# A change to a kernel

A Trainium2 kernel in raw Bass. Each change is traced through the code before it is run; then its result is given, and at the end why.

## The inputs

From the reference program:

~~~python
D_MODEL = 1024
BATCH = 1
SEQ = 2048
DEPTH = 1
DEC_BATCH = 1
DEC_SEQ = 64
PAST_LEN = 512
CHUNK = 64
EPS = 1e-6
GLA_HEADS = 4
GLA_DK = 64
GLA_DV = 128
GLA_KW = GLA_HEADS * GLA_DK
GLA_VW = GLA_HEADS * GLA_DV
GLA_RANK = 16
GLA_TAU = 16.0
POOL_WINDOWS = (2, 4, 8, 16)
POOL_GROUPS = 4
POOL_GW = 128
POOL_W = POOL_GROUPS * POOL_GW
POOL_BUF = 15
GDN_HEADS = 4
GDN_DK = 128
GDN_DV = 128
GDN_KW = GDN_HEADS * GDN_DK
GDN_VW = GDN_HEADS * GDN_DV
CONV_W = 4
GDN_CONV_CH = 2 * GDN_KW + GDN_VW
N_BRANCH = 3
SPLIT_SIZES = (GLA_KW, GLA_KW, GLA_VW, GLA_RANK, GLA_VW,
               POOL_W, POOL_W,
               GDN_CONV_CH, GDN_HEADS, GDN_HEADS, GDN_VW,
               N_BRANCH * D_MODEL)
D_IN = sum(SPLIT_SIZES)
kernel_name = 'hybrid_gla_pool_gdn_stream_step'
_drawn_inputs = setup_inputs
def setup_inputs(seed: int = 0) -> dict:
    key = jax.random.key(seed)
    ks = jax.random.split(key, 24)
    f32 = jnp.float32
    def nrm(k, shape, scale):
        return jax.random.normal(k, shape, f32) * scale
    dt = jnp.exp(jax.random.uniform(ks[21], (DEPTH, GDN_HEADS), f32, math.log(1e-3), math.log(1e-1)))
    return {
        'x_prompt': nrm(ks[0], (BATCH, SEQ, D_MODEL), 1.0),
        'x_sample': nrm(ks[1], (DEC_BATCH, DEC_SEQ, D_MODEL), 1.0),
        'state_gla': nrm(ks[2], (DEPTH, DEC_BATCH, GLA_HEADS, GLA_DK, GLA_DV), 0.3),
        'state_gdn': nrm(ks[3], (DEPTH, DEC_BATCH, GDN_HEADS, GDN_DK, GDN_DV), 0.1),
        'cache_gdn_conv': nrm(ks[4], (DEPTH, DEC_BATCH, CONV_W - 1, GDN_CONV_CH), 1.0),
        'cache_pool': nrm(ks[5], (DEPTH, DEC_BATCH, POOL_BUF, POOL_W), 1.0),
        'norm_pre': 1.0 + nrm(ks[6], (DEPTH, D_MODEL), 0.05),
        'w_in': nrm(ks[7], (DEPTH, D_MODEL, D_IN), D_MODEL ** -0.5),
        'gla_wf2': nrm(ks[8], (DEPTH, GLA_RANK, GLA_KW), GLA_RANK ** -0.5),
        'gla_bf': nrm(ks[9], (DEPTH, GLA_KW), 0.1),
        'gla_norm': 1.0 + nrm(ks[10], (DEPTH, GLA_VW), 0.05),
        'gla_wo': nrm(ks[11], (DEPTH, GLA_VW, D_MODEL), GLA_VW ** -0.5),
        'pool_w': nrm(ks[12], (DEPTH, POOL_GROUPS, POOL_GW, POOL_GW), POOL_GW ** -0.5),
        'pool_scale': 1.0 + nrm(ks[13], (DEPTH, POOL_W), 0.1),
        'pool_wo': nrm(ks[14], (DEPTH, POOL_W, D_MODEL), POOL_W ** -0.5),
        'gdn_conv': nrm(ks[15], (DEPTH, CONV_W, GDN_CONV_CH), CONV_W ** -0.5),
        'gdn_a_log': jnp.log(jax.random.uniform(ks[16], (DEPTH, GDN_HEADS), f32, 1.0, 16.0)),
        'gdn_dt_bias': dt + jnp.log(-jnp.expm1(-dt)),
        'gdn_norm': 1.0 + nrm(ks[17], (DEPTH, GDN_VW), 0.05),
        'gdn_wo': nrm(ks[18], (DEPTH, GDN_VW, D_MODEL), GDN_VW ** -0.5),
        'w_out': nrm(ks[19], (DEPTH, D_MODEL, D_MODEL), D_MODEL ** -0.5),
        'norm_post': 1.0 + nrm(ks[20], (DEPTH, D_MODEL), 0.05),
    }
def setup_inputs(seed=0):
    import zlib
    import numpy as np
    out = dict(_drawn_inputs(seed))
    spreads = {}
    factors = {}
    for name, (base, spread) in spreads.items():
        noise = np.random.default_rng([zlib.crc32(name.encode()), seed]).standard_normal(out[name].shape)
        drawn = base * np.exp(spread * noise) if base else spread * noise
        out[name] = jnp.asarray(drawn.astype(out[name].dtype))
    for name, factor in factors.items():
        out[name] = (out[name] * factor).astype(out[name].dtype)
    return out
~~~

## The kernel

This version passes the check below. Parts that the changes do not touch are left out, as marked.

~~~python
from contextlib import ExitStack
import concourse.bass as bass
from concourse import mybir
F32 = mybir.dt.float32
F32R = mybir.dt.float32r
ALU = mybir.AluOpType
ACT = mybir.ActivationFunctionType
P = 128
DM = 1024
KD = DM // P
NP_ = 2048
NS_ = 64
NT = NP_ + NS_
TILES = 6
TW = NT // TILES
HEADS = 4
CHUNKS = NP_ // P
EPS = 1e-6
LEVELS = 7
ROW = 2144
POOL_HALO = 15
CONV_HALO = 3
# ... lines 23 to 26 left out
M_UPPER = 0
M_NEG = M_UPPER + P
M_POS = M_NEG + P
# ... lines 30 to 37 left out
F_CONV = F_POOL + 8
# ... lines 39 to 44 stand in the diff
A_COPY = 1
# ... lines 46 to 49 left out
R_LOGF = 8
# ... lines 51 to 54 left out
R_END = 31
# ... lines 56 to 65 left out
    def add(self, semaphore):
        self.semaphores.append(semaphore)
        return semaphore
# ... lines 69 to 81 left out
def norm_phase(nc, d, hi, lo, consts):
    tiles = CHUNKS + 1
    with ExitStack() as ctx, Held(nc) as held:
        def sb(name, shape, dt=F32):
            return ctx.enter_context(nc.sbuf_tensor(name, shape, dt))
        def sem(name):
            return held.add(nc.alloc_semaphore(name))
# ... lines 89 to 96 left out
        turned = ctx.enter_context(nc.psum_tensor("turned", [P, 2, KD, P], F32))
# ... lines 98 to 104 left out
        scaled_ready = sem("scaled_ready")
# ... lines 106 to 111 stand in the diff
                sp.dma_start(consts[:, :], d["consts"]).then_inc(gain_landed, 16)
                sp.dma_start(gain[:, :], d["norm_pre"].to_broadcast([P, DM])).then_inc(gain_landed, 16)
                sp.dma_start(x_in[:, 0], d["x_prompt"][0:P, :]).then_inc(x_landed[0], 16)
                sp.dma_start(x_in[:, 1], d["x_prompt"][P:2 * P, :]).then_inc(x_landed[1], 16)
                with sp.Fori(1, CHUNKS // 2) as i:
# ... lines 117 to 123 left out
            def _(act):
                def statistics(t, i, u):
                    act.wait_ge(x_landed[u], i * 16 + 16)
                    nc.scalar.activation(squares[:, :], x_in[:, u], ACT.Square,
                                         accum_out=sums[:, u:u + 1]).then_inc(sums_ready, 1)
                    act.wait_ge(sums_ready, t + 1)
                    nc.scalar.activation(logs[:, u:u + 1], sums[:, u:u + 1], ACT.Ln, bias=eps[:, 0:1],
                                         scale=1.0 / DM).then_inc(logs_ready, 1)
# ... lines 132 to 149 stand in the diff
                def scale(t, u):
# ... lines 151 to 161 stand in the diff
                scale(1, 1)
                low(0, 0)
# ... lines 164 to 177 stand in the diff
                    pe.wait_ge(scaled_ready, t + 1)
                    for k in range(KD):
                        mm = nc.tensor.transpose(turned[:, u, k], x_scaled[:, u, k * P:(k + 1) * P], ident)
                    mm.then_inc(turned_ready, 1)
# ... lines 182 to 184 left out
                with pe.Fori(1, CHUNKS // 2) as i:
                    for u in range(2):
                        pe.wait_ge(lo_ready, i * 2 + (u - 1))
# ... lines 188 to 194 stand in the diff
        def sem(name):
            return held.add(nc.alloc_semaphore(name))
        w_raw = sb("w_raw", [P, 2, DM])
        w_hi = sb("w_hi", [P, 2, KD, P], F32R)
        w_lo = sb("w_lo", [P, 2, KD, P], F32R)
        X = sb("row_x", [P, 2, ROW])
        Y = sb("row_y", [P, 2, ROW])
        T = sb("row_t", [P, ROW])
# ... lines 203 to 211 left out
        zero = sb("zero", [P, 1])
        zeros = zero[:, 0:1].rearrange("p (a b) -> p a b", b=1).to_broadcast([P, KD, P])
        ones = consts[:, C_ONES:C_ONES + P]
        zero_set = sem("zero_set")
# ... lines 216 to 219 left out
        dense_ready = sem("dense_ready")
# ... lines 221 to 244 left out
        norm_ready = sem("norm_ready")
# ... lines 246 to 251 stand in the diff
        with nc.Block() as block:
            @block.gpsimd
            def _(pool):
                def split(i, f, p):
                    pool.wait_ge(w_landed[p], i * 16 + 16)
                    raw = w_raw[:, p].rearrange("p (k m) -> p k m", k=KD)
                    nc.gpsimd.tensor_tensor(w_hi[:, p], raw, zeros, ALU.add).then_inc(w_high, 1)
# ... lines 259 to 272 left out
            def _(pe):
                def project(f, p, own, before):
                    pe.wait_ge(w_split, f + 1)
                    for t in range(TILES):
                        if t >= 2:
# ... lines 278 to 289 stand in the diff
                    return act_free, n
# ... lines 291 to 493 left out
            def _(dve):
# ... lines 495 to 646 left out
                conv_silu(8, 1, last=True)
                conv(9, 0, 4 * 16)
                conv_silu(9, 0, last=True)
                conv(10, 1, 5 * 16)
# ... lines 651 to 661 stand in the diff
                    sp.dma_start(w_raw[:, p], d["w_in"][bass.ds(f, 1)].rearrange("a p n -> p (a n)")) \
                        .then_inc(w_landed[p], 16)
                load(0, 0, 0)
# ... lines 665 to 683 left out
                def store(dst, row, ready, count, stored):
                    sp.wait_ge(ready, count)
                    sp.dma_start(dst, row).then_inc(stored, 16)
# ... lines 687 to 694 left out
                store(feat[:, R_LOGF], T[:, 0:NT], logf_ready, 1, special_stored)
                copied(1, 1)
                copied(1, 0)
                store(feat[:, R_LOGF + 1], T[:, 0:NT], logf_ready, 2, special_stored)
                store(feat[:, R_GB], X[:, 0, 0:NT], logf_ready, 2, special_stored)
# ... lines 700 to 705 stand in the diff
                        sp.wait_ge(dve_free, i * (2 * TILES) + (2 - p) * TILES)
                        sp.dma_start(feat[:, bass.ds(i * 2 + (R_GLA_Z + 1 - p), 1)]
# ... lines 708 to 730 left out
                with sp.Fori(0, EARLY_GATES // 2 - 2) as i:
                    for p in (1, 0):
                        load_next(i * 2 + (F_GATE + 3 - p), p)
                        sp.wait_ge(act_free, i * (2 * TILES) + (A_GATE + 2 - p) * TILES)
                        sp.dma_start(gates[:, bass.ds(i * 2 + (1 - p), 1)].rearrange("p a n -> p (a n)"),
                                     Y[:, p, 0:NT]).then_inc(gate_stored[p], 16)
                for n in range(EARLY_GATES - 4, EARLY_GATES):
# ... lines 738 to 746 stand in the diff
            return ctx.enter_context(nc.sbuf_tensor(name, shape, dt))
        def bank(name, shape=(P, HEADS, P)):
# ... lines 749 to 754 stand in the diff
        decay_beta = sb("decay_beta", [P, 2, HEADS])
        g_col = sb("g_col", [P, HEADS])
# ... lines 757 to 777 stand in the diff
        F = sb("F", [P, LEVELS + 2, 2, P])
        KF = sb("KF", [P, LEVELS + 1, 2, P])
        QF = sb("QF", [P, LEVELS + 1, 2, P])
        masked = sb("masked", [P, HEADS, LEVELS, HALF])
        gla_att = sb("gla_att", [P, HEADS, P])
        gla_v = sb("gla_v", [P, HEADS, P])
# ... lines 784 to 790 stand in the diff
        x_bank = bank("x_bank")
        pair_bank = bank("pair_bank", (P, 8, HALF))
        gate_bank = bank("gate_bank", (P, 2, 512))
        ring = [bank("ring0"), bank("ring1"), bank("ring2")]
        ident = consts[:, C_IDENT:C_IDENT + P]
# ... lines 796 to 812 left out
        S = {n: held.add(nc.alloc_semaphore(n)) for n in PE_ + DVE_ + ACT_ + POOL_}
        z_ready = held.add(nc.alloc_semaphore("z_ready"))
        z_taken = held.add(nc.alloc_semaphore("z_taken"))
        xt_products = held.add(nc.alloc_semaphore("xt_products"))
        xt_updated = held.add(nc.alloc_semaphore("xt_updated"))
        x_turned = held.add(nc.alloc_semaphore("x_turned"))
        x_taken = held.add(nc.alloc_semaphore("x_taken"))
# ... lines 820 to 825 stand in the diff
        gate_stored = [held.add(nc.alloc_semaphore(f"late_gate_stored{p}")) for p in range(2)]
        in_landed = [held.add(nc.alloc_semaphore(f"in_landed{p}")) for p in range(2)]
        masks_landed = held.add(nc.alloc_semaphore("masks_landed"))
        eps_ready = held.add(nc.alloc_semaphore("eps_ready"))
        state_landed = held.add(nc.alloc_semaphore("state_landed"))
        state_stored = held.add(nc.alloc_semaphore("state_stored"))
        state_zero = held.add(nc.alloc_semaphore("state_zero"))
        out_stored = held.add(nc.alloc_semaphore("out_stored"))
        outg_stored = held.add(nc.alloc_semaphore("outg_stored"))
        feat, outs, gates = d["feat"], d["branch_out"], d["gates"]
        def now(eng, name, c):
            eng.wait_ge(S[name], c + (2 if name in EARLY else 1))
        def before(eng, name, c):
            assert name in EARLY, name
            eng.wait_ge(S[name], c + 1)
# ... lines 841 to 844 left out
        def half_of(h):
            return slice(64 * (h % 2), 64 * (h % 2) + 64)
        def levels_of(n):
            return n.bit_length() - 1
        with nc.Block() as block:
            @block.sync
# ... lines 851 to 866 stand in the diff
                    now(sp, "out_ready", c)
                    sp.dma_start(outs[:, 8:12, bass.ds(c * P, n)], out_sb[0][:, :, 0:n]).then_inc(out_stored, 16)
                sp.sem_inc(out_stored, 16)
                sp.sem_inc(outg_stored, 16)
# ... lines 871 to 891 stand in the diff
                sp.dma_start(d["new_gdn_prompt"].rearrange("h d v -> d h v"), state[:, :, :]).then_inc(state_stored, 16)
# ... lines 893 to 910 left out
            def per_chunk(eng, chunk):
                with eng.Fori(0, CHUNKS // 2) as i:
                    chunk(i * 2, i, 0, P)
                    chunk(i * 2 + 1, i, 1, P)
                chunk(CHUNKS, CHUNKS // 2, 0, NS_)
            @block.tensor
            def _(pe):
                matmul, transpose = nc.tensor.matmul, nc.tensor.transpose
                def chunk(c, i, p, n):
                    I = inputs[:, p]
                    L = levels_of(n)
# ... lines 922 to 936 stand in the diff
                    pe.wait_ge(in_landed[p], i * 16 + 16)
                    before(pe, "SSQ_taken", c)
                    transpose(ring[0][0:n, 0], I[:, R_GB, 0:n], ident).then_inc(S["gbt"], 1)
                    before(pe, "SSQg_taken", c)
# ... lines 941 to 1056 left out
                                    start=False, stop=True)
                    mm.then_inc(S["Og"], 1)
# ... lines 1059 to 1065 stand in the diff
                    now(pe, "q_dec_ready", c)
                    now(pe, "U_taken", c)
                    for h in range(HEADS):
                        matmul(ring[0][:, h, 0:n], U[0:n, h], att[0:n, h, 0:n], start=True, stop=False)
# ... lines 1070 to 1090 left out
            def _(act):
# ... lines 1092 to 1151 left out
                act.sem_inc(gate_taken, 2)
                per_chunk(act, chunk)
# ... lines 1154 to 1173 stand in the diff
                    tt(k_dec[:, :, 0:n], I[:, R_GDN_K:R_GDN_K + 4, 0:n], e_row[:, :, 0:n],
                       ALU.mult).then_inc(S["k_dec_ready"], 1)
                    now(pool, "KK_taken", c)
                    tt(M0[0:n, :, 0:n], M[0:n, :, 0:n], over_heads(masks[0:n, M_LOW:M_LOW + n]),
                       ALU.mult).then_inc(S["M0_ready"], 1)
# ... lines 1179 to 1184 stand in the diff
                    for b in range(2):
                        last = tt(QF[:, :, b, 0:n], q[:, :, b].to_broadcast([P, LEVELS + 1, n]),
                                  F[:, 0:LEVELS + 1, b, 0:n], ALU.mult)
# ... lines 1188 to 1193 stand in the diff
                    for l in range(L):
                        s = 1 << l
                        own = second_halves(gla_att[0:n, :, 0:n], s)
                        ins = tt(own, own, halves_packed(masked[0:n, :, l, 0:n // 2], s), ALU.add)
                        if l < L - 1:
                            ins.then_inc(att_added, 1)
                            pool.wait_ge(att_added, c * (LEVELS - 1) + (l + 1))
                        else:
# ... lines 1202 to 1214 stand in the diff
                def chunk(c, i, p, n):
                    I = inputs[:, p]
                    L = levels_of(n)
                    def over_heads(x, m=HEADS):
                        return x.rearrange("p (a b) -> p a b", a=1).to_broadcast([n, m, n])
                    def per_token(x, w=P):
                        return x.rearrange("p (a b) -> p a b", b=1).to_broadcast([n, HEADS, w])
                    beta = decay_beta[0:n, 1]
                    dve.wait_ge(in_landed[p], i * 16 + 16)
                    for b in range(2):
                        last = nc.vector.tensor_tensor_scan(b_sum[:, b, 0:n], ones[:, 0:n], I[:, R_LOGF + b, 0:n],
# ... lines 1226 to 1255 left out
                    for h in range(HEADS):
                        last = stt(M[0:n, h, 0:n], ring[1][0:n, h, 0:n], beta[:, h:h + 1], dec_kk[0:n, h, 0:n],
# ... lines 1258 to 1264 left out
                    for b in range(2):
                        k = I[:, R_GLA_K + b:R_GLA_K + b + 1, 0:n].to_broadcast([P, LEVELS + 1, n])
                        last = tt(KF[:, :, b, 0:n], k, F[:, 1:LEVELS + 2, b, 0:n], ALU.mult)
                    last.then_inc(S["KF_ready"], 1)
                    now(dve, "m0t", c)
                    tt(XT[0:n, :, 0:n], over_heads(ident[0:n, 0:n]), ring[1][0:n, :, 0:n],
# ... lines 1271 to 1277 stand in the diff
                           level_masks[0:n, 0:L, 0:n // 2], ALU.mult).then_inc(pairs_masked, 1)
                    for l in range(1, L):
# ... lines 1280 to 1287 left out
                        if l == 1:
                            now(dve, "diag", c)
                            tt(gla_att[0:n, :, 0:n], ring[0][0:n, :, 0:n], over_heads(ident[0:n, 0:n]),
                               ALU.mult).then_inc(S["diag_taken"], 1)
# ... lines 1292 to 1294 left out
                        new = second_halves(XT[0:n, :, 0:n], s)
# ... lines 1296 to 1306 stand in the diff
                    now(dve, "dS", c)
                    for h in range(HEADS):
                        last = stt(state[:, h], state[:, h], e_row[:, h, n - 1:n], ring[1][:, h], ALU.mult, ALU.add)
                    last.then_inc(S["dS_taken"], 1)
                    now(dve, "dSg", c)
                    for h in range(HEADS):
                        rows = half_of(h)
                        last = stt(gla_state[rows, h], gla_state[rows, h], F[rows, 0, h // 2, n - 1:n],
# ... lines 1315 to 1324 left out
class LateWeights:
    FIRST = 4
    BYTES = 4
# ... lines 1328 to 1346 left out
def branch_phase(nc, d, late):
    K = 12
    TT = 256
    TILES_B = NP_ // TT
    with ExitStack() as ctx, Held(nc) as held:
        def sb(name, shape, dt=F32):
            return ctx.enter_context(nc.sbuf_tensor(name, shape, dt))
        def sem(name):
            return held.add(nc.alloc_semaphore(name))
# ... lines 1356 to 1363 left out
        part = sb("part", [P, 2, TT])
        merged = sb("merged", [P, 2, TT])
# ... lines 1366 to 1373 left out
        outs, gates = d["branch_out"], d["gates"]
        def load_o(sp, t, n=TT):
            sp.dma_start(o_raw[:, :, 0:n], outs[:, :, bass.ds(t * TT, n)]).then_inc(o_landed, 16)
        def load_gates(sp, t, half, n=TT):
# ... lines 1378 to 1407 left out
                def store(t, m, n=TT):
                    sp.wait_ge(merged_ready, t * KD + (m + 1))
                    sp.dma_start(d["merged"][:, m, bass.ds(t * TT, n)], merged[:, m % 2, 0:n]) \
                        .then_inc(merged_stored[m % 2], 16)
# ... lines 1412 to 1461 left out
                def low(t, p, n):
                    dve.wait_ge(o_high, t + 1)
                    nc.vector.tensor_tensor(o_lo[:, p, :, 0:n], o_raw[:, :, 0:n],
                                            o_hi[:, p, :, 0:n].bitcast(F32), ALU.subtract).then_inc(o_split, 1)
# ... lines 1466 to 1507 left out
def output_phase(nc, d, late):
    with ExitStack() as ctx, Held(nc) as held:
        def sb(name, shape, dt=F32):
            return ctx.enter_context(nc.sbuf_tensor(name, shape, dt))
        def sem(name):
            return held.add(nc.alloc_semaphore(name))
        w_hi = sb("wout_hi", [P, KD, DM], F32R)
        w_lo = sb("wout_lo", [P, KD, DM], F32R)
# ... lines 1516 to 1552 left out
                def load(t, p, n=P):
                    x = d["x_prompt"][bass.ds(t * P, P), :] if n == P else d["x_sample"]
                    sp.dma_start(m_raw[:, p, :, 0:n], d["merged"][:, :, bass.ds(t * P, n)]).then_inc(m_landed[p], 16)
                    sp.dma_start(x_in[0:n, p], x).then_inc(x_landed[p], 16)
                def store(t, p, n=P):
                    y_out = d["y_prompt"][bass.ds(t * P, P), :] if n == P else d["y_sample"]
                    sp.wait_ge(result_ready, t + 1)
                    sp.dma_start(y_out, result[0:n, p]).then_inc(stored[p], 16)
# ... lines 1561 to 1576 left out
                def high(t, i, p, n):
                    act.wait_ge(m_landed[p], i * 16 + 16)
                    if not (isinstance(t, int) and t < 2):
                        act.wait_ge(y_ready, t - 1)
                    nc.scalar.copy(m_hi[:, p, :, 0:n], m_raw[:, p, :, 0:n]).then_inc(m_high, 1)
                def statistics(t, p, n):
                    act.wait_ge(y_ready, t + 1)
                    if not (isinstance(t, int) and t < 2):
                        act.wait_ge(normed_ready, t - 1)
                    nc.scalar.activation(squares[0:n], y[0:n, p], ACT.Square,
                                         accum_out=stat[0:n, p, 0:1]).then_inc(sum_ready, 1)
                    act.wait_ge(sum_ready, t + 1)
                    nc.scalar.activation(stat[0:n, p, 1:2], stat[0:n, p, 0:1], ACT.Ln, bias=eps[0:n, 0:1],
                                         scale=1.0 / DM).then_inc(log_ready, 1)
                    act.wait_ge(log_ready, t + 1)
                    nc.scalar.activation(stat[0:n, p, 2:3], stat[0:n, p, 1:2], ACT.Exp,
                                         scale=-0.5).then_inc(rstd_ready, 1)
# ... lines 1594 to 1643 left out
                def low(t, p, n):
                    dve.wait_ge(m_high, t + 1)
                    nc.vector.tensor_tensor(m_lo[:, p, :, 0:n], m_raw[:, p, :, 0:n],
                                            m_hi[:, p, :, 0:n].bitcast(F32), ALU.subtract).then_inc(m_split, 1)
# ... lines 1648 to 1683 left out
def program(nc, d):
    with Held(nc) as held:
# ... lines 1686 to 1699 stand in the diff
def shape_constants():
    import numpy as np
    c = np.zeros((P, C_END), np.float32)
    m = np.zeros((P, M_END), np.float32)
# ... lines 1704 to 1711 left out
    for n in range(LEVELS):
        s = 1 << n
        low = (row // (2 * s) == col // (2 * s)) & (row // s % 2 == 1) & (col // s % 2 == 0)
# ... lines 1715 to 1724 left out
        part = w[:, cols:cols + P]
# ... lines 1726 to 1759 left out
_OUTS = {
    "y_prompt": (NP_, DM), "y_sample": (NS_, DM),
    "new_gla_prompt": (HEADS, 64, P), "new_gdn_prompt": (HEADS, P, P),
    "new_conv_prompt": (P, 12, CONV_HALO), "new_pool_prompt": (P, 4, POOL_HALO),
# ... lines 1764 to 1770 stand in the diff
    from concourse.bass_utils import run_bass_kernel_spmd
# ... lines 1772 to 1791 left out
~~~

## The check

Each version is built for the chip and then run in the instruction-level simulator with its race detector on. The run must end, and the outputs must be finite and agree with the reference within bounds. A version can fail by a data race, a semaphore race, a deadlock, NaN or inf, wrong values, a read of memory that it has not written, or a refusal by the build. The simulator fills memory that was never written with NaN and refuses most reads of bytes that still belong to an earlier tile.

## Change 1, to the kernel above

~~~diff
--- before.py
+++ after.py
@@ -39,6 +39,7 @@
 F_GATE = F_CONV + 12
 F_END = F_GATE + 24
 LATE_GATES = CHUNKS
+HALF_TOKENS = NT // 2
 EARLY_GATES = 24 - LATE_GATES
 F_LATE = F_GATE + EARLY_GATES
 A_SPECIAL = 0
@@ -106,6 +107,12 @@
         turned_ready = sem("turned_ready")
         hi_ready = sem("hi_ready")
         lo_ready = sem("lo_ready")
+        MIDDLE = HALF_TOKENS // P
+        CUT = HALF_TOKENS - MIDDLE * P
+        def pieces(t, n, where):
+            if where is None:
+                return ((0, slice(MIDDLE * P, HALF_TOKENS), slice(0, CUT)), (1, slice(0, P - CUT), slice(CUT, P)))
+            return ((where, bass.ds(t * P - where * HALF_TOKENS, n), slice(0, n)),)
         with nc.Block() as block:
             @block.sync
             def _(sp):
@@ -132,18 +139,28 @@
                     act.wait_ge(logs_ready, t + 1)
                     nc.scalar.activation(rstd[:, u:u + 1], logs[:, u:u + 1], ACT.Exp,
                                          scale=-0.5).then_inc(rstd_ready, 1)
-                def high(t, u, n=P):
+                def high(t, u, n=P, where=0):
                     act.wait_ge(turned_ready, t + 1)
-                    nc.scalar.copy(hi[:, :, bass.ds(t * P, n)], turned[:, u, :, 0:n]).then_inc(hi_ready, 1)
+                    for half, cols, own in pieces(t, n, where):
+                        last = nc.scalar.copy(hi[half][:, :, cols], turned[:, u, :, own])
+                    last.then_inc(hi_ready, 1)
+                def pair(i, where):
+                    statistics(i * 2 + 1, i, 1)
+                    high(i * 2, 0, where=where)
+                    statistics(i * 2 + 2, i + 1, 0)
+                    high(i * 2 + 1, 1, where=where)
                 use_log_exp_tables(nc)
                 act.wait_ge(eps_set, 1)
                 statistics(0, 0, 0)
-                with act.Fori(0, CHUNKS // 2) as i:
-                    statistics(i * 2 + 1, i, 1)
-                    high(i * 2, 0)
-                    statistics(i * 2 + 2, i + 1, 0)
-                    high(i * 2 + 1, 1)
-                high(CHUNKS, 0, NS_)
+                with act.Fori(0, MIDDLE // 2) as i:
+                    pair(i, 0)
+                statistics(MIDDLE + 1, MIDDLE // 2, 1)
+                high(MIDDLE, 0, where=None)
+                statistics(MIDDLE + 2, MIDDLE // 2 + 1, 0)
+                high(MIDDLE + 1, 1, where=1)
+                with act.Fori(MIDDLE // 2 + 1, CHUNKS // 2) as i:
+                    pair(i, 1)
+                high(CHUNKS, 0, NS_, 1)
             @block.vector
             def _(dve):
                 nc.vector.memset(eps[:, :], EPS).then_inc(eps_set, 1)
@@ -151,11 +168,19 @@
                     dve.wait_ge(rstd_ready, t + 1)
                     nc.vector.scalar_tensor_tensor(x_scaled[:, u], x_in[:, u], rstd[:, u:u + 1], gain[:, :],
                                                    ALU.mult, ALU.mult).then_inc(scaled_ready, 1)
-                def low(t, u, n=P):
+                def low(t, u, n=P, where=0):
                     dve.wait_ge(hi_ready, t + 1)
-                    nc.vector.tensor_tensor(lo[:, :, bass.ds(t * P, n)], turned[:, u, :, 0:n],
-                                            hi[:, :, bass.ds(t * P, n)].bitcast(F32),
-                                            ALU.subtract).then_inc(lo_ready, 1)
+                    for half, cols, own in pieces(t, n, where):
+                        last = nc.vector.tensor_tensor(lo[half][:, :, cols], turned[:, u, :, own],
+                                                       hi[half][:, :, cols].bitcast(F32), ALU.subtract)
+                    last.then_inc(lo_ready, 1)
+                def pair(i, where, second):
+                    dve.wait_ge(turned_ready, i * 2)
+                    scale(i * 2 + 1, 1)
+                    low(i * 2, 0, where=where)
+                    dve.wait_ge(turned_ready, i * 2 + 1)
+                    scale(i * 2 + 2, 0)
+                    low(i * 2 + 1, 1, where=second)
                 dve.wait_ge(gain_landed, 32)
                 scale(0, 0)
                 dve.wait_ge(rstd_ready, 2)
@@ -164,14 +189,12 @@
                 dve.wait_ge(turned_ready, 1)
                 scale(2, 0)
                 low(1, 1)
-                with dve.Fori(1, CHUNKS // 2) as i:
-                    dve.wait_ge(turned_ready, i * 2)
-                    scale(i * 2 + 1, 1)
-                    low(i * 2, 0)
-                    dve.wait_ge(turned_ready, i * 2 + 1)
-                    scale(i * 2 + 2, 0)
-                    low(i * 2 + 1, 1)
-                low(CHUNKS, 0, NS_)
+                with dve.Fori(1, MIDDLE // 2) as i:
+                    pair(i, 0, 0)
+                pair(MIDDLE // 2, None, 1)
+                with dve.Fori(MIDDLE // 2 + 1, CHUNKS // 2) as i:
+                    pair(i, 1, 1)
+                low(CHUNKS, 0, NS_, 1)
             @block.tensor
             def _(pe):
                 def turn(t, u):
@@ -188,7 +211,7 @@
                         turn(i * 2 + u, u)
                 pe.wait_ge(lo_ready, CHUNKS - 1)
                 turn(CHUNKS, 0)
-def project_phase(nc, d, hi, lo, h_all, consts):
+def project_phase(nc, d, hi, lo, consts):
     with ExitStack() as ctx, Held(nc) as held:
         def sb(name, shape, dt=F32):
             return ctx.enter_context(nc.sbuf_tensor(name, shape, dt))
@@ -246,6 +269,7 @@
         qkv_ready = sem("qkv_ready")
         qkv_stored = [sem("qkv_stored0"), sem("qkv_stored1")]
         caches_stored = sem("caches_stored")
+        h_saved = sem("h_saved")
         gate_stored = [sem("gate_stored0"), sem("gate_stored1")]
         feat, gates, outs = d["feat"], d["gates"], d["branch_out"]
         PARAMS = 12 * 16
@@ -278,12 +302,13 @@
                             pe.wait_ge(own[0], own[1] * TILES + (t - 1))
                         elif before is not None:
                             pe.wait_ge(before[0], before[1] * TILES + (TILES + t - 1))
+                        h_hi, h_lo = hi[t // 3], lo[t // 3]
                         for k in range(KD):
-                            cols = slice(t * TW, (t + 1) * TW)
+                            cols = slice(t % 3 * TW, (t % 3 + 1) * TW)
                             out = dense[:, t % 2, 0:TW]
-                            nc.tensor.matmul(out, w_hi[:, p, k], hi[:, k, cols], start=(k == 0), stop=False)
-                            nc.tensor.matmul(out, w_hi[:, p, k], lo[:, k, cols], start=False, stop=False)
-                            mm = nc.tensor.matmul(out, w_lo[:, p, k], hi[:, k, cols], start=False,
+                            nc.tensor.matmul(out, w_hi[:, p, k], h_hi[:, k, cols], start=(k == 0), stop=False)
+                            nc.tensor.matmul(out, w_hi[:, p, k], h_lo[:, k, cols], start=False, stop=False)
+                            mm = nc.tensor.matmul(out, w_lo[:, p, k], h_hi[:, k, cols], start=False,
                                                   stop=(k == KD - 1))
                         mm.then_inc(dense_ready, 1)
                 def by_act(n):
@@ -651,11 +676,6 @@
                 conv_silu(10, 1, last=True)
                 conv(11, 0, 5 * 16)
                 conv_silu(11, 0, last=True)
-                for t in range(TILES):
-                    dve.wait_ge(dense_ready, (F_LATE - 1) * TILES + t + 1)
-                    cols = slice(t * TW, (t + 1) * TW)
-                    nc.vector.tensor_tensor(h_all[:, :, cols], hi[:, :, cols].bitcast(F32),
-                                            lo[:, :, cols].bitcast(F32), ALU.add)
             @block.sync
             def _(sp):
                 def load(i, f, p):
@@ -700,6 +720,8 @@
                 with sp.Fori(2, 4) as i:
                     for p in (1, 0):
                         copied(i, p)
+                sp.dma_start(d["h_second"][:, 0], hi[1][:, :, :].bitcast(F32)).then_inc(h_saved, 16)
+                sp.dma_start(d["h_second"][:, 1], lo[1][:, :, :].bitcast(F32)).then_inc(h_saved, 16)
                 with sp.Fori(0, 4) as i:
                     for p in (1, 0):
                         load_next(i * 2 + (F_SILU + 1 - p), p)
@@ -738,9 +760,10 @@
                     p = 1 - n % 2
                     store(gates[:, n], Y[:, p, 0:NT], act_free, (A_GATE + n + 1) * TILES, gate_stored[p])
                 sp.wait_ge(caches_stored, 4 * 16)
+                sp.wait_ge(h_saved, 2 * 16)
                 for p in range(2):
                     sp.wait_ge(gate_stored[p], EARLY_GATES // 2 * 16)
-def chunk_phase(nc, d, consts, h_all, late):
+def chunk_phase(nc, d, consts, h_hi, h_lo, h_bytes, late):
     TURNS = LEVELS - 2
     with ExitStack() as ctx, Held(nc) as held:
         def sb(name, shape, dt=F32):
@@ -749,6 +772,9 @@
             return ctx.enter_context(nc.psum_tensor(name, list(shape), F32))
         masks = sb("masks", [P, M_END])
         gate_w = sb("gate_w", [P, 2, KD, P])
+        gate_w_hi = sb("gate_w_hi", [P, 2, KD, P], F32R)
+        gate_w_lo = sb("gate_w_lo", [P, 2, KD, P], F32R)
+        zero = sb("chunk_zero", [P, 1])
         gate_row = sb("gate_row", [P, 2, TW])
         eps = sb("chunk_eps", [P, 1])
         inputs = sb("inputs", [P, 2, R_END, P])
@@ -757,21 +783,18 @@
         g_row = sb("g_row", [P, HEADS, P])
         e_row = sb("e_row", [P, HEADS, P])
         d_col = sb("d_col", [P, HEADS])
-        diff = sb("diff", [P, HEADS, P])
         dec_kk = sb("dec_kk", [P, HEADS, P])
         dec_qk = sb("dec_qk", [P, HEADS, P])
         M = sb("M", [P, HEADS, P])
         M0 = sb("M0", [P, HEADS, P])
         X = sb("X", [P, HEADS, P])
         XT = sb("XT", [P, HEADS, P])
-        XTb = sb("XTb", [P, HEADS, P])
         Z = sb("Z", [P, HEADS, HALF])
         att = sb("att", [P, HEADS, P])
         k_dec = sb("k_dec", [P, HEADS, P])
         q_dec = sb("q_dec", [P, HEADS, P])
         k_tok = sb("k_tok", [P, HEADS, P])
         v_tok = sb("v_tok", [P, HEADS, P])
-        rhs = sb("rhs", [P, HEADS, P])
         U = sb("U", [P, HEADS, P])
         state = sb("state", [P, HEADS, P])
         b_sum = sb("b_sum", [P, 2, P])
@@ -784,7 +807,6 @@
         gla_k = sb("gla_k", [P, 2, P])
         gla_state = sb("gla_state", [P, HEADS, P])
         sq = [sb("sq_gdn", [P, HEADS, P]), sb("sq_gla", [P, HEADS, P])]
-        oz = [sb("oz_gdn", [P, HEADS, P]), sb("oz_gla", [P, HEADS, P])]
         out_sb = [sb("out_gdn", [P, HEADS, P]), sb("out_gla", [P, HEADS, P])]
         level_bank = bank("level_bank", (P, 2, HEADS, HALF))
         z_bank, xt_bank = level_bank[:, 0], level_bank[:, 1]
@@ -820,6 +842,10 @@
         pairs_ready = held.add(nc.alloc_semaphore("pairs_ready"))
         pairs_masked = held.add(nc.alloc_semaphore("pairs_masked"))
         att_added = held.add(nc.alloc_semaphore("att_added"))
+        h_landed = [held.add(nc.alloc_semaphore(f"h_landed{t}")) for t in range(3)]
+        gate_w_high = held.add(nc.alloc_semaphore("gate_w_high"))
+        gate_w_split = held.add(nc.alloc_semaphore("gate_w_split"))
+        zero_set = held.add(nc.alloc_semaphore("chunk_zero_set"))
         gate_w_landed = [held.add(nc.alloc_semaphore(f"gate_w_landed{p}")) for p in range(2)]
         gate_ready = held.add(nc.alloc_semaphore("gate_ready"))
         gate_taken = held.add(nc.alloc_semaphore("gate_taken"))
@@ -851,16 +877,33 @@
             def _(sp):
                 def load(c, p, n=P):
                     sp.dma_start(inputs[:, p, :, 0:n], feat[:, :, bass.ds(c * P, n)]).then_inc(in_landed[p], 16)
-                def load_gate_w(block, p):
-                    sp.dma_start(gate_w[:, p].rearrange("p k m -> p (k m)"),
-                                 d["w_in"][bass.ds(block + F_LATE, 1)].rearrange("a p n -> p (a n)")) \
-                        .then_inc(gate_w_landed[p], 16)
-                def store_gates(c):
-                    for t in range(TILES):
-                        sp.wait_ge(gate_taken, c * TILES + (t + 3))
-                        sp.dma_start(gates[:, bass.ds(c + EARLY_GATES, 1), t * TW:(t + 1) * TW]
-                                     .rearrange("p a n -> p (a n)"), gate_row[:, t % 2]) \
-                            .then_inc(gate_stored[t % 2], 16)
+                def load_gate_w(c, r, half):
+                    block = c * 2 + (F_LATE + r - half * LATE_GATES)
+                    sp.dma_start(gate_w[:, r].rearrange("p k m -> p (k m)"),
+                                 d["w_in"][bass.ds(block, 1)].rearrange("a p n -> p (a n)")) \
+                        .then_inc(gate_w_landed[r], 16)
+                def gate_traffic(c, half, next_half, swap=False):
+                    if next_half is not None:
+                        sp.wait_ge(gate_w_split, c * 2 + 1)
+                        load_gate_w(c + 1, 0, next_half)
+                    for T in range(TILES):
+                        r, t = T // 3, T % 3
+                        sp.wait_ge(gate_taken, c * TILES + (T + 3))
+                        sp.dma_start(gates[:, bass.ds(c * 2 + (EARLY_GATES + r - half * LATE_GATES), 1),
+                                           half * HALF_TOKENS + t * TW:half * HALF_TOKENS + (t + 1) * TW]
+                                     .rearrange("p a n -> p (a n)"), gate_row[:, T % 2]) \
+                            .then_inc(gate_stored[T % 2], 16)
+                        if T == 0 and next_half is not None:
+                            sp.wait_ge(gate_w_split, c * 2 + 2)
+                            load_gate_w(c + 1, 1, next_half)
+                        if swap and r == 1:
+                            cols = slice(t * TW, (t + 1) * TW)
+                            for part in range(2):
+                                sp.dma_start(h_bytes[:, part, :, cols], d["h_second"][:, part, :, cols]) \
+                                    .then_inc(h_landed[t], 16)
+                    if half == 1 and next_half is not None:
+                        for t in range(3):
+                            sp.sem_inc(h_landed[t], 32)
                 def store(c, n=P):
                     now(sp, "outg_ready", c)
                     sp.dma_start(outs[:, 0:4, bass.ds(c * P, n)], out_sb[1][:, :, 0:n]).then_inc(outg_stored, 16)
@@ -871,21 +914,31 @@
                 for q in range(2):
                     sp.sem_inc(gate_stored[q], 16)
                 load(0, 0)
-                load_gate_w(0, 0)
+                for r in range(2):
+                    load_gate_w(0, r, 0)
+                for t in range(3):
+                    sp.sem_inc(h_landed[t], 32 * (CHUNKS // 2))
                 sp.dma_start(masks[:, :], d["masks"]).then_inc(masks_landed, 16)
                 load(1, 1)
-                load_gate_w(1, 1)
-                with sp.Fori(0, CHUNKS // 2 - 1) as i:
+                def outputs(c, p):
+                    store(c)
+                    load(c + 2, p)
+                with sp.Fori(0, CHUNKS // 4 - 1) as i:
                     for p in range(2):
-                        c = i * 2 + p
-                        store_gates(c)
-                        load_gate_w(i * 2 + (p + 2), p)
-                        store(c)
-                        load(i * 2 + (p + 2), p)
-                store_gates(CHUNKS - 2)
+                        gate_traffic(i * 2 + p, 0, 0)
+                        outputs(i * 2 + p, p)
+                gate_traffic(CHUNKS // 2 - 2, 0, 0)
+                outputs(CHUNKS // 2 - 2, 0)
+                gate_traffic(CHUNKS // 2 - 1, 0, 1, swap=True)
+                outputs(CHUNKS // 2 - 1, 1)
+                with sp.Fori(CHUNKS // 4, CHUNKS // 2 - 1) as i:
+                    for p in range(2):
+                        gate_traffic(i * 2 + p, 1, 1)
+                        outputs(i * 2 + p, p)
+                gate_traffic(CHUNKS - 2, 1, 1)
                 store(CHUNKS - 2)
                 load(CHUNKS, 0, NS_)
-                store_gates(CHUNKS - 1)
+                gate_traffic(CHUNKS - 1, 1, None)
                 store(CHUNKS - 1)
                 now(sp, "dS_taken", CHUNKS - 1)
                 now(sp, "dSg_taken", CHUNKS - 1)
@@ -922,15 +975,20 @@
                     sample = isinstance(c, int) and c == CHUNKS
                     steps = [0]
                     def gate_products(count):
+                        count *= 3
                         for g in range(steps[0], 0 if sample else steps[0] + count):
-                            t, k = g // KD, g % KD
-                            if g == 0:
-                                pe.wait_ge(gate_w_landed[p], i * 16 + 16)
-                            if k == 0:
-                                pe.wait_ge(gate_taken, c * TILES + (t + 1))
-                            mm = matmul(gate_bank[:, t % 2, 0:TW], gate_w[:, p, k],
-                                        h_all[:, k, t * TW:(t + 1) * TW], start=(k == 0), stop=(k == KD - 1))
-                            if k == KD - 1:
+                            T, k, part = g // (3 * KD), g // 3 % KD, g % 3
+                            r, t = T // 3, T % 3
+                            if g % (9 * KD) == 0:
+                                pe.wait_ge(gate_w_split, c * 2 + (r + 1))
+                            if k == 0 and part == 0:
+                                pe.wait_ge(gate_taken, c * TILES + (T + 1))
+                                pe.wait_ge(h_landed[t], c * 32 + 32)
+                            w = gate_w_lo if part == 2 else gate_w_hi
+                            h = h_lo if part == 1 else h_hi
+                            mm = matmul(gate_bank[:, T % 2, 0:TW], w[:, r, k], h[:, k, t * TW:(t + 1) * TW],
+                                        start=(k == 0 and part == 0), stop=(k == KD - 1 and part == 2))
+                            if k == KD - 1 and part == 2:
                                 mm.then_inc(gate_ready, 1)
                         steps[0] += count
                     gate_products(4)
@@ -1059,7 +1117,7 @@
                     now(pe, "R_taken", c)
                     now(pe, "XTb_ready", c)
                     for h in range(HEADS):
-                        mm = matmul(ring[2][0:n, h], XTb[0:n, h, 0:n], rhs[0:n, h], start=True, stop=True)
+                        mm = matmul(ring[2][0:n, h], XT[0:n, h, 0:n], U[0:n, h], start=True, stop=True)
                     mm.then_inc(S["U"], 1)
                     gate_products(3)
                     now(pe, "kdtg_taken", c)
@@ -1154,20 +1212,28 @@
             @block.gpsimd
             def _(pool):
                 tt = nc.gpsimd.tensor_tensor
+                zeros = zero[:, 0:1].rearrange("p (a b) -> p a b", b=1).to_broadcast([P, KD, P])
+                def split_gate_w(c, r):
+                    pool.wait_ge(gate_w_landed[r], c * 16 + 16)
+                    tt(gate_w_hi[:, r], gate_w[:, r], zeros, ALU.add).then_inc(gate_w_high, 1)
+                    pool.wait_ge(gate_w_high, c * 2 + (r + 1))
+                    tt(gate_w_lo[:, r], gate_w[:, r], gate_w_hi[:, r].bitcast(F32),
+                       ALU.subtract).then_inc(gate_w_split, 1)
                 def chunk(c, i, p, n):
                     I = inputs[:, p]
+                    sample = isinstance(c, int) and c == CHUNKS
                     def over_heads(x):
                         return x.rearrange("p (a b) -> p a b", a=1).to_broadcast([n, HEADS, n])
                     now(pool, "grow_taken", c)
                     now(pool, "gcol_taken", c)
-                    tt(diff[0:n, :, 0:n], g_row[0:n, :, 0:n],
+                    before(pool, "QK_taken", c)
+                    tt(dec_qk[0:n, :, 0:n], g_row[0:n, :, 0:n],
                        g_col[0:n].rearrange("p (a b) -> p a b", b=1).to_broadcast([n, HEADS, n]),
                        ALU.subtract).then_inc(S["diff_ready"], 1)
                     now(pool, "diff_ready", c)
                     before(pool, "KK_taken", c)
-                    tt(dec_kk[0:n, :, 0:n], diff[0:n, :, 0:n], over_heads(masks[0:n, M_POS:M_POS + n]), ALU.add)
-                    before(pool, "QK_taken", c)
-                    tt(dec_qk[0:n, :, 0:n], diff[0:n, :, 0:n], over_heads(masks[0:n, M_NEG:M_NEG + n]),
+                    tt(dec_kk[0:n, :, 0:n], dec_qk[0:n, :, 0:n], over_heads(masks[0:n, M_POS:M_POS + n]), ALU.add)
+                    tt(dec_qk[0:n, :, 0:n], dec_qk[0:n, :, 0:n], over_heads(masks[0:n, M_NEG:M_NEG + n]),
                        ALU.add).then_inc(S["dec_args"], 1)
                     now(pool, "e_row_ready", c)
                     before(pool, "O", c)
@@ -1179,6 +1245,9 @@
                     now(pool, "M0_ready", c)
                     tt(X[0:n, :, 0:n], over_heads(ident[0:n, 0:n]), M0[0:n, :, 0:n],
                        ALU.subtract).then_inc(S["X_ready"], 1)
+                    if not sample:
+                        pool.wait_ge(gate_taken, c * TILES + 2)
+                        split_gate_w(c, 1)
                     now(pool, "F_ready", c)
                     before(pool, "Og", c)
                     q = I[:, R_GLA_Q:R_GLA_Q + 2, 0:n].rearrange("p (l b) t -> p l b t", l=1)
@@ -1188,6 +1257,9 @@
                     last.then_inc(S["QF_ready"], 1)
                     tt(q_dec[:, :, 0:n], I[:, R_GDN_Q:R_GDN_Q + 4, 0:n], e_row[:, :, 0:n],
                        ALU.mult).then_inc(S["q_dec_ready"], 1)
+                    if not (isinstance(c, int) and c >= CHUNKS - 1):
+                        pool.wait_ge(gate_ready, c * TILES + 3)
+                        split_gate_w(c + 1, 0)
                     now(pool, "diag_taken", c)
                     pool.wait_ge(pairs_masked, c * HEADS + (HEADS + 1))
                     L = levels_of(n)
@@ -1202,13 +1274,19 @@
                             ins.then_inc(S["gla_att_ready"], 1)
                     now(pool, "rs_ready", c)
                     now(pool, "O_scaled", c)
-                    pool.wait_ge(out_stored, c * 16 + 16)
-                    tt(out_sb[0][:, :, 0:n], oz[0][:, :, 0:n], sq[0][:, :, 0:n], ALU.mult).then_inc(S["out_ready"], 1)
+                    tt(out_sb[0][:, :, 0:n], out_sb[0][:, :, 0:n], sq[0][:, :, 0:n], ALU.mult).then_inc(S["out_ready"], 1)
                     now(pool, "rsg_ready", c)
-                    pool.wait_ge(outg_stored, c * 16 + 16)
-                    tt(out_sb[1][:, :, 0:n], oz[1][:, :, 0:n], sq[1][:, :, 0:n], ALU.mult).then_inc(S["outg_ready"], 1)
+                    tt(out_sb[1][:, :, 0:n], out_sb[1][:, :, 0:n], sq[1][:, :, 0:n], ALU.mult).then_inc(S["outg_ready"], 1)
                 preload(pool, POOL_)
-                per_chunk(pool, chunk)
+                nc.gpsimd.memset(zero[:, :], 0.0).then_inc(zero_set, 1)
+                pool.wait_ge(zero_set, 1)
+                split_gate_w(0, 0)
+                with pool.Fori(0, CHUNKS // 2 - 1) as i:
+                    chunk(i * 2, i, 0, P)
+                    chunk(i * 2 + 1, i, 1, P)
+                chunk(CHUNKS - 2, None, 0, P)
+                chunk(CHUNKS - 1, None, 1, P)
+                chunk(CHUNKS, None, 0, NS_)
             @block.vector
             def _(dve):
                 tt, stt, cp = nc.vector.tensor_tensor, nc.vector.scalar_tensor_tensor, nc.vector.tensor_copy
@@ -1271,7 +1349,7 @@
                        ALU.subtract).then_inc(S["m0t_taken"], 1)
                     now(dve, "R", c)
                     now(dve, "vt_taken", c)
-                    tt(rhs[0:n], v_tok[0:n], ring[2][0:n], ALU.subtract).then_inc(S["R_taken"], 1)
+                    tt(U[0:n], v_tok[0:n], ring[2][0:n], ALU.subtract).then_inc(S["R_taken"], 1)
                     def take_pairs(h):
                         dve.wait_ge(pairs_ready, c * HEADS + h + 1)
                         tt(masked[0:n, h, 0:L, 0:n // 2], pair_bank[0:n, 0:L, 0:n // 2],
@@ -1296,11 +1374,11 @@
                         tt(new, new, halves_packed(xt_bank[0:n, :, 0:n // 2], s),
                            ALU.subtract).then_inc(xt_updated, 1)
                     dve.wait_ge(xt_updated, c * (LEVELS - 1) + (L - 1))
-                    tt(XTb[0:n, :, 0:n], XT[0:n, :, 0:n], per_token(beta, n), ALU.mult).then_inc(S["XTb_ready"], 1)
+                    tt(XT[0:n, :, 0:n], XT[0:n, :, 0:n], per_token(beta, n), ALU.mult).then_inc(S["XTb_ready"], 1)
                     def scale_outputs(name, which, z):
                         now(dve, name + "_squared", c)
-                        before(dve, "out_ready" if which == 0 else "outg_ready", c)
-                        tt(oz[which][:, :, 0:n], ring[which][:, :, 0:n], I[:, z:z + 4, 0:n],
+                        dve.wait_ge(out_stored if which == 0 else outg_stored, c * 16 + 16)
+                        tt(out_sb[which][:, :, 0:n], ring[which][:, :, 0:n], I[:, z:z + 4, 0:n],
                            ALU.mult).then_inc(S[name + "_scaled"], 1)
                     scale_outputs("Og", 1, R_GLA_Z)
                     scale_outputs("O", 0, R_GDN_Z)
@@ -1686,14 +1764,16 @@
         h_offset = (nc.sbuf_base + 31) // 32 * 32
         late = LateWeights(nc, held, h_offset)
         with ExitStack() as ctx:
-            h_all = nc.alloc_sbuf_tensor_at("h_all", [P, KD, NT], F32, offset=h_offset)
-            hi = ctx.enter_context(nc.sbuf_tensor("h_hi", [P, KD, NT], F32R))
+            def halves(context, names):
+                return [context.enter_context(nc.sbuf_tensor(n, [P, KD, HALF_TOKENS], F32R)) for n in names]
+            hi_0, lo_0 = halves(ctx, ("h_hi_first", "h_lo_first"))
             consts = ctx.enter_context(nc.sbuf_tensor("constants", [P, C_END], F32))
             with ExitStack() as early:
-                lo = early.enter_context(nc.sbuf_tensor("h_lo", [P, KD, NT], F32R))
-                norm_phase(nc, d, hi, lo, consts)
-                project_phase(nc, d, hi, lo, h_all, consts)
-            chunk_phase(nc, d, consts, h_all, late)
+                hi_1, lo_1 = halves(early, ("h_hi_second", "h_lo_second"))
+                norm_phase(nc, d, (hi_0, hi_1), (lo_0, lo_1), consts)
+                project_phase(nc, d, (hi_0, hi_1), (lo_0, lo_1), consts)
+            h_bytes = nc.alloc_sbuf_tensor_at("h_bytes", [P, 2, KD, HALF_TOKENS], F32, offset=h_offset)
+            chunk_phase(nc, d, consts, hi_0, lo_0, h_bytes, late)
         with nc.sbuf_tensor("late_bytes", [P, late.words], F32):
             branch_phase(nc, d, late)
             output_phase(nc, d, late)
@@ -1764,7 +1844,8 @@
     "new_gla_sample": (HEADS, 64, P), "new_gdn_sample": (HEADS, P, P),
     "new_conv_sample": (P, 12, CONV_HALO), "new_pool_sample": (P, 4, POOL_HALO),
 }
-_SCRATCH = {"feat": (P, R_END, NT), "gates": (P, 24, NT), "branch_out": (P, 12, NT), "merged": (P, KD, NT)}
+_SCRATCH = {"feat": (P, R_END, NT), "gates": (P, 24, NT), "branch_out": (P, 12, NT), "merged": (P, KD, NT),
+            "h_second": (P, 2, KD, HALF_TOKENS)}
 def kernel(**inputs):
     import numpy as np
     import concourse.bacc as bacc
~~~

### Trace

1. Hunks, in order.
- `HALF_TOKENS` = 2112 // 2 = 1056 = 3 × `TW` (352).
- Norm phase: `MIDDLE` = 8, `CUT` = 32; `pieces`, `high` and `low` write halves of `hi`/`lo`; the ACT and DVE loops split at tile 8.
- Project phase: PE reads `hi[t // 3]`; the DVE block writing `h_all` goes; SP saves `hi[1]`, `lo[1]` to `h_second` (`h_saved`).
- Chunk phase: new `gate_w_hi`, `gate_w_lo` (F32R) and `zero`; `diff`, `XTb`, `rhs`, `oz` go; semaphores `h_landed[0..2]`, `gate_w_high`, `gate_w_split`, `chunk_zero_set`.
- SP: `load_gate_w`, `gate_traffic`, swap into `h_bytes`.
- PE: three matmuls per step; the U matmul reads `XT`, `U`.
- Pool: `split_gate_w`, `dec_qk` in place, `out_sb` in place, new loop.
- DVE: `U`, `XT` in place; `out_sb` written after `out_stored`.
- `program`: four half tensors, `h_bytes` at `h_offset`, scratch `h_second`.

2. Norm indices. Tile 7: `ds(896,128)` ends at 1024 in half 0. Tile 8 (tokens 1024..1151): 32 columns to half 0 at 1024..1055, 96 to half 1 at 0..95. Tile 9: `ds(1152-1056,128)` = 96..223. Tile 16: `ds(992,64)` ends at 1056. ACT runs pairs 0..3, the unrolled pair 4, pairs 5..7; `statistics(9,4,1)` and `statistics(10,5,0)` match `pair(4)`. DVE runs 1..3, 4, 5..7. For tile 8 `hi_ready` rides on the second copy; the Trainium skill, page "PSUM — Partial Sum Buffer", states that ScalarE, VectorE and GpSimdE queues are strict FIFO. The two copies write disjoint tensors. Both halves are covered exactly.

3. Project. t = 0..2 reads half 0, t = 3..5 half 1, columns 0..1055. The removed block held only waits on `dense_ready`, guarding writes that are gone. The `h_second` stores read bytes written in the previous Block and are closed by `sp.wait_ge(h_saved, 2 * 16)`, the full total of both.

4. Gate coverage. c = 0..7: gates 8+2c+r = 8..23, tokens 0..1055. c = 8, half 1: 16+8+r−16 = 8+r; c = 15 gives 22, 23. `gate_traffic(7,0,1)` loads block 16+F_LATE+r−16 = F_LATE+r. Steps per chunk: 48 × 3 = 144 = 6 × 24. `g % 72 == 0` hits g = 0 (r = 0) and g = 72 (T = 3, r = 1). All 16 late gates get both halves.

5. Split counts. Pool order: (0,0), then per chunk (c,1), (c+1,0). `gate_w_split` reaches 2c+1 after (c,0) and 2c+2 after (c,1), as PE and SP wait. In `split_gate_w(c,r)`, `gate_w_high >= 2c+r+1` is that split's own increment. `gate_w_landed[r]` gets one DMA per chunk; the wait is 16c+16, and the reload waits on the split that read `gate_w[:, r]`. Last: (15,1) in chunk 15; (16,0) is skipped because c = 15 is an int; `gate_traffic(15,1,None)` loads nothing. Totals agree.

6. Can a split overwrite weights PE still reads? (c,1) waits `gate_taken >= 6c+2`; with the preload of 2 that is 6c takes, so T = 5 of chunk c−1 is done. (c+1,0) waits `gate_ready >= 6c+3`, T = 2 of chunk c done. Both slots are guarded.

7. Deadlock? PE at g = 72 needs (c,1), which follows Pool's `X_ready`. Pool then waits `gate_ready >= 6c+3` after `q_dec_ready` and before `gla_att_ready`. PE completes T = 2 at old step 24, so it must reach that step without `gla_att_ready` and after the inputs of `X_ready`. The placement of `gate_products` calls is left out. On SP, the wait for split 2c+2 stands before the store of T = 1; ACT's take of T = 3 needs that store, and split (c,1) needs no T ≥ 3. No printed cycle.

8. `h_landed[t]`. Preload 256 meets 32c+32 for c ≤ 7. In chunk 7 the swap of columns t follows `gate_taken >= 42+T+3`, T = 3+t: take number 42+T+1, the last half-0 reader of those columns. Two DMAs give 288, the wait of chunk 8; no other increment precedes them. `gate_traffic(8)` adds 32 (320) after `gate_taken >= 56`, which follows PE's chunk-8 waits. `gate_traffic(14)` gives 512 = 15×32+32. Each wait has one way to be met.

9. The alias. `h_bytes` is [P, 2, 8, 1056] fp32 at `h_offset`, 67,584 bytes; `hi_0` and `lo_0` are 33,792 each, allocated first from the base, so part 0 overlays `hi_0` and part 1 `lo_0`, provided `LateWeights` takes no space first (left out; the old `hi` would have collided with `h_all` unless the base was moved past that region). This conflicts: in the old code `h_all` sat at `h_offset` while `hi` was allocated next and both were live, so `hi` did not start at `h_offset`. With `h_all` gone, where `hi_0` starts is open; the deciding lines are left out.

10. Who writes what PE reads in chunk 8? The matmul reads `h[:, k, ...]` under the names `h_hi_first` and `h_lo_first`. Those names were written in the norm phase; the half-1 bytes are written under the name `h_bytes`, as F32. The check refuses most reads of bytes belonging to an earlier tile; here the latest writer is another tensor name over the same bytes. `h_bytes` is also allocated before chunk 0, whose reads use the older names. If ownership goes by last write, chunk 8's first matmul reads bytes owned by `h_bytes`. The Trainium skill does not say how an F32R operand fed by an F32 DMA through an alias is treated; it states in "DMA: Bandwidth & Descriptors" that a float32r destination always casts, which the F32 alias avoids on the SP queue.

11. Pool neighbours. `tt(dec_kk, dec_qk, ...)` reads `dec_qk` and carries no increment; the next instruction, `tt(dec_qk, dec_qk, ...)`, overwrites it with no wait. Before, both read `diff` and wrote separate tensors. This is a same-engine write after read. The Trainium skill, "GPSIMD Engine Reference", says consecutive Pool instructions are no barrier between cores, but each core serves its own 16 partitions; both instructions use the same partitions, so each core reads before it writes. A detector treating the pair as unordered would report it; the hazard is possible, not shown. The first write to `dec_qk` is behind `before(pool, "QK_taken", c)`. `zero` is behind `zero_set`.

12. `U`, `XT`, `out_sb`. DVE writes `U` after `now(dve,"R",c)`, a PE increment of chunk c that follows the chunk c−1 matmuls reading `U`. The U matmul waits `R_taken` and `XTb_ready`; the later writer signalled by `U_taken` is left out. `XT` in place follows `xt_updated`. DVE writes `out_sb` after `out_stored >= 16c+16`: preload 16 plus c stores, each issued after `out_ready`. Pool's GDN multiply has `now(pool,"O_scaled",c)`. The GLA multiply has only `rsg_ready`, but DVE issues `Og` scaling before `O` scaling, and Pool has already waited `O_scaled`; the old read of `oz[1]` used the same chain, which rests on DVE FIFO order.

13. Space. Chunk phase: persistent bytes fall from 135,168 to 67,584; additions are 16 KiB less 10 KiB. Project falls from three full tensors to two. No overflow.

14. Weighing. Counts, coverage and waits close. The riskiest accesses are the chunk-8 reads through `h_hi_first` of bytes written as `h_bytes`, ordered by `pe.wait_ge(h_landed[t], c * 32 + 32)` but under another name on every schedule, and the Pool write after read of step 11, met in chunk 0 but ordered per core. The name mismatch ranks first as certain if ownership is tracked; the forecast is a refused read.

Verdict before the run: it reads memory that it has not written, or goes out of bounds (chance of passing: 42 in 100).

### Result

The version read memory that it had not written, or went out of bounds.

~~~text
RuntimeError: Attempt to read data for sbuf tensor h_hi_first (id: 9) accessed memory that's potentially conflicting with
  - h_bytes_6678 (line 1775, 
~~~

## Why change 1 failed

Another version passed the same check. Against the failing version (the hunks that bear on the fault; 6 others are left out):

~~~diff
--- before.py
+++ after.py
@@ -763,7 +763,7 @@
                 sp.wait_ge(h_saved, 2 * 16)
                 for p in range(2):
                     sp.wait_ge(gate_stored[p], EARLY_GATES // 2 * 16)
-def chunk_phase(nc, d, consts, h_hi, h_lo, h_bytes, late):
+def chunk_phase(nc, d, consts, h_hi, h_lo, late):
     TURNS = LEVELS - 2
     with ExitStack() as ctx, Held(nc) as held:
         def sb(name, shape, dt=F32):
@@ -896,14 +897,9 @@
                         if T == 0 and next_half is not None:
                             sp.wait_ge(gate_w_split, c * 2 + 2)
                             load_gate_w(c + 1, 1, next_half)
-                        if swap and r == 1:
-                            cols = slice(t * TW, (t + 1) * TW)
-                            for part in range(2):
-                                sp.dma_start(h_bytes[:, part, :, cols], d["h_second"][:, part, :, cols]) \
-                                    .then_inc(h_landed[t], 16)
                     if half == 1 and next_half is not None:
                         for t in range(3):
-                            sp.sem_inc(h_landed[t], 32)
+                            sp.sem_inc(h_good[t], 1)
                 def store(c, n=P):
                     now(sp, "outg_ready", c)
                     sp.dma_start(outs[:, 0:4, bass.ds(c * P, n)], out_sb[1][:, :, 0:n]).then_inc(outg_stored, 16)
@@ -1219,9 +1218,16 @@
                     pool.wait_ge(gate_w_high, c * 2 + (r + 1))
                     tt(gate_w_lo[:, r], gate_w[:, r], gate_w_hi[:, r].bitcast(F32),
                        ALU.subtract).then_inc(gate_w_split, 1)
-                def chunk(c, i, p, n):
+                def load_h(t):
+                    pool.wait_ge(gate_taken, (CHUNKS // 2 - 1) * TILES + (t + 6))
+                    cols = slice(t * TW, (t + 1) * TW)
+                    for part, h in enumerate((h_hi, h_lo)):
+                        nc.gpsimd.dma_start(h[:, :, cols], d["h_second"][:, part, :, cols].bitcast(F32R)) \
+                            .then_inc(h_landed[t], 16)
+                def chunk(c, p, n):
                     I = inputs[:, p]
                     sample = isinstance(c, int) and c == CHUNKS
+                    swap = isinstance(c, int) and c == CHUNKS // 2 - 1
                     def over_heads(x):
                         return x.rearrange("p (a b) -> p a b", a=1).to_broadcast([n, HEADS, n])
                     now(pool, "grow_taken", c)
@@ -1772,8 +1788,7 @@
                 hi_1, lo_1 = halves(early, ("h_hi_second", "h_lo_second"))
                 norm_phase(nc, d, (hi_0, hi_1), (lo_0, lo_1), consts)
                 project_phase(nc, d, (hi_0, hi_1), (lo_0, lo_1), consts)
-            h_bytes = nc.alloc_sbuf_tensor_at("h_bytes", [P, 2, KD, HALF_TOKENS], F32, offset=h_offset)
-            chunk_phase(nc, d, consts, hi_0, lo_0, h_bytes, late)
+            chunk_phase(nc, d, consts, hi_0, lo_0, late)
         with nc.sbuf_tensor("late_bytes", [P, late.words], F32):
             branch_phase(nc, d, late)
             output_phase(nc, d, late)
~~~

The rule comes from the message and the check: most reads under one SBUF name of bytes that another tensor holds are refused, a matmul operand's among them. `h_bytes = nc.alloc_sbuf_tensor_at(..., offset=h_offset)` covers 2 × 8 × 1056 × 4 = 67,584 bytes, and the message confirms that it overlaps `h_hi_first`. In chunk 7 the swap, `sp.dma_start(h_bytes[:, part, :, cols], d["h_second"][:, part, :, cols])`, fills columns t under that name. The matmul operand `h[:, k, t * TW:(t + 1) * TW]` then reads them as `h_hi_first`. The message names the tensors, not the instruction; the reader is likely chunk 8's first gate matmul (T = 0, columns 0..351), behind `h_landed[0] >= 288`.

The passing version drops `h_bytes` and the swap, and `load_h` writes `h_hi` and `h_lo` under their own names with `nc.gpsimd.dma_start`. GpSimd is needed because `load_h` writes through the F32R pattern: the Trainium skill, "DMA: Bandwidth & Descriptors", says a float32r destination always casts, and only SWDGE casts. Writer and reader now share a name, which removes the conflict itself. The write-after-read guard keeps its value, `gate_taken >= 48 + t`.

The printed waits order write and read, so likely only the checker objects; on a chip this also needs part 0 to overlay `h_hi_first` and part 1 to overlay `h_lo_first` exactly, which left-out lines decide (not run). The in-place `dec_qk` pair, the trace's second doubt, does not appear in the printed hunks; whether the passing version changed it is not shown.

The trace in hindsight. Step 10 decided it: chunk 8 reads `h_hi_first` over bytes written as `h_bytes`. Step 11's "The first write to `dec_qk` is behind `before(pool, "QK_taken", c)`. `zero` is behind `zero_set`" holds, and step 5's "the reload waits on the split" and step 8's 256, 288, 320, 512 also recount. Step 9's inference that the old `hi` could not start at `h_offset` because it was live together with `h_all` does not follow: the removed DVE block wrote each tile's columns of `h_all` only after the last projection had read them, and `hi` stayed allocated without being passed to the old `chunk_phase`, so `h_all` likely lay over `hi`. In that case step 13's 135,168 bytes and three full tensors count the same bytes twice. Step 9 rested on left-out `LateWeights` lines; the message settles that `h_bytes` overlaps `h_hi_first`. Step 10's ownership rule was a guess that the message confirms, without naming the chunk. Step 7's deadlock doubt rested on left-out `gate_products` calls; step 12 on the unseen `U_taken` writer. Six hunks of the passing version are left out, so it is not shown whether those lines and step 11's pair stand unchanged there; the chip is not run.

To carry over. When a change refills a live SBUF tensor through a second tensor placed with `alloc_sbuf_tensor_at`, compare the name the DMA writes with the name the later matmul reads: correct semaphore counts do not satisfy the check if the names differ. A DMA into an F32R tensor through an F32R pattern counts as a cast and goes on the GpSimd queue.
